# A change to a kernel

A Trainium2 kernel in raw Bass. Each change is traced through the code before it is run; then its result is given, and at the end why.

## The inputs

From the reference program:

~~~python
D_MODEL = 1024
BATCH = 1
SEQ = 256
DEPTH = 1
MEM_LEN = 256
MOBA_HEADS = 8
MOBA_HEAD_DIM = 64
MOBA_BLOCK = 256
MOBA_TOPK = 3
MOBA_Q_CHUNK = 32
RET_HEADS = 4
RET_QK_DIM = 128
RET_V_DIM = 128
RET_CHUNK = 128
ROPE_BASE = 10000.0
MEM_HEADS = 4
MEM_HEAD_DIM = 128
REL_BUCKETS = 32
REL_MAX_DIST = 2048
D_FF = 2816
CONV_WIDTH = 3
EPS = 1e-6
NEG_INF = -1e30
MOBA_W = MOBA_HEADS * MOBA_HEAD_DIM
RET_QK_W = RET_HEADS * RET_QK_DIM
RET_V_W = RET_HEADS * RET_V_DIM
MEM_W = MEM_HEADS * MEM_HEAD_DIM
IN_SIZES = (MOBA_W, MOBA_W, MOBA_W, RET_QK_W, RET_QK_W, RET_V_W, RET_V_W, MEM_W, D_MODEL, D_MODEL, D_MODEL)
IN_SPLIT_AT = tuple(int(s) for s in np.cumsum(IN_SIZES)[:-1])
D_IN = int(sum(IN_SIZES))
DEPTH_2 = 2
CHUNK = 64
RMS_EPS = 1e-6
M_HEADS = 4
M_HEAD_DIM = D_MODEL // 4
M_WIDTH = M_HEADS * M_HEAD_DIM
CONV_K = 4
P_GROUPS = 4
P_WINDOWS = (2, 4, 8, 16)
P_GROUP_DIM = D_MODEL // 4
P_WIDTH = P_GROUPS * P_GROUP_DIM
A_OUT_IN = M_WIDTH + P_WIDTH
C_HEADS = 8
def setup_inputs(seed=0):
    out = dict(first_inputs(seed))
    for name, value in second_inputs(seed + 1).items():
        if name != "x":
            out[name + "_2"] = value
    return out
def setup_inputs(seed=0):
    import zlib
    import numpy as np
    out = dict(_drawn_inputs(seed))
    spreads = {}
    factors = {'g_mix': 2.688,
     'ret_gn_gain': 5.795,
     'g_mem': 8.0,
     'g_ffn': 2.864,
     'conv_b': 2.73,
     'a_conv_b_2': 4.038,
     'a_head_norm_g_2': 7.662,
     'a_skip_2': 8.0,
     'c_norm_g_2': 8.0,
     'c_q_norm_g_2': 8.0,
     'c_kv_norm_g_2': 8.0,
     'c_qn_g_2': 8.0,
     'c_kn_g_2': 8.0}
    for name, (base, spread) in spreads.items():
        noise = np.random.default_rng([zlib.crc32(name.encode()), seed]).standard_normal(out[name].shape)
        drawn = base * np.exp(spread * noise) if base else spread * noise
        out[name] = jnp.asarray(drawn.astype(out[name].dtype))
    for name, factor in factors.items():
        out[name] = (out[name] * factor).astype(out[name].dtype)
    return out
~~~

## The kernel

This version passes the check below. Parts that the changes do not touch are left out, as marked.

~~~python
from contextlib import ExitStack
import numpy as np
import concourse.bass as bass
from concourse import mybir
F32 = mybir.dt.float32
F32R = mybir.dt.float32r
I32 = mybir.dt.int32
ALU = mybir.AluOpType
ACT = mybir.ActivationFunctionType
AX = mybir.AxisListType.X
P = 128
D = 1024
S = 256
T = S // P
KB = D // P
PIECE = 2048
RING = 3
EPS = 1e-6
SEED = float(0x5f3759df - (1 << 30) - (1 << 22))
NEG = -1e30
FF = 2816
FB = FF // P
# ... lines 23 to 28 stand in the diff
    ("wout", 4, 2, "res"), ("up", 22, 22, "dve"), ("down", 11, 2, "res"),
    ("xp", 4, 2, "dve"), ("zp", 4, 4, "dve"), ("pool", 1, 4, "dve"), ("xm", 4, 4, "dve"),
    ("om", 4, 2, "act"), ("zm", 4, 4, "dve"), ("wv", 1, 2, "act"), ("wq", 1, 4, "act"),
    ("wk", 1, 4, "act"), ("aout", 8, 2, "res"),
    ("cu", 4, 2, "act"), ("ukv", 2, 4, "act"), ("uq", 3, 3, "act"), ("cz", 4, 2, "dve"),
# ... lines 34 to 37 left out
def plan():
# ... lines 39 to 41 left out
    for name, np_, nc_, owner in PHASES:
        first[name] = (at, len(chunks))
        for c in range(nc_):
# ... lines 45 to 49 left out
            elif name in ("down", "aout", "cout"):
                end, inside = at + np_ - 1, False
            elif name in CROSSED:
# ... lines 53 to 60 left out
def p0(name):
    return FIRST[name][0]
def c0(name):
    return FIRST[name][1]
# ... lines 65 to 103 left out
LATE_SPLIT = (p0("up"), p0("xp") - 1, p0("xp"), p0("xp") + 1, p0("cu") - 1, p0("cu"), p0("cu") + 1)
PARTED = p0("cu") + 3
JOBS = [head_at(n) for n in range(MOBA0, MEM0 + MEM_H)]
def job(kind, h):
    return JOBS.index((kind, h))
SMAX = [j for j in range(len(JOBS)) if JOBS[j][0] != "ret"]
TURNED = [j for j in range(len(JOBS)) if JOBS[j][0] != "moba" or JOBS[j][1] % 2 == 0]
def program(nc, ins, out):
    ctx = ExitStack()
    with ctx:
        def sb(name, shape, dt=F32):
            return ctx.enter_context(nc.sbuf_tensor(name, shape, dt))
        def sem(name):
            return ctx.enter_context(nc.semaphore(name))
        def overlay(size, *groups):
            made = []
            for group in groups:
                with ExitStack() as own:
                    made.append([own.enter_context(nc.sbuf_tensor(*g)) for g in group])
            sb(f"overlay_{groups[0][0][0]}", [P, size // 4], F32)
            return made
# ... lines 125 to 136 stand in the diff
            [("sq", [P, 2, T, 2, 512], F32)])
        [[tok], [hthi, htlo, gbuf, ubuf, gfin],
         [ybhi, yblo, om, xmhi, xmlo, zm, xc], [_1, _2, _3, q_ml, k_ml],
         [_4, _5, _6, wsum_p, _20, zp, xpc, wsum],
         [cz, qn_c, qp_c, kn_c, v_c, kpe, cu, cqhi, cqlo], [_7, _8, _9, _10, _11, _12, ohi, olo]] = overlay(
            57344,
            [("tok", [P, 14, T, 512], F32)],
            [("hthi", [P, FB, S], F32R), ("htlo", [P, FB, S], F32R),
             ("gbuf", [P, 2, 2, S], F32), ("ubuf", [P, 2, 2, S], F32), ("gfin", [P, D], F32)],
            [("ybhi", [P, KB, S], F32R), ("yblo", [P, KB, S], F32R), ("om", [P, T, D], F32),
             ("xmhi", [P, KB, S], F32R), ("xmlo", [P, KB, S], F32R), ("zm", [P, KB, S], F32),
             ("xc", [P, KB, S], F32)],
            [("f1", [P, PIECE], F32), ("f2", [P, PIECE], F32), ("f3", [P, PIECE], F32),
             ("q_ml", [P, KB, S], F32), ("k_ml", [P, KB, S], F32)],
            [("f4", [P, PIECE], F32), ("f5", [P, PIECE], F32), ("f6", [P, PIECE], F32),
             ("wsum_p", [P, 2, 2, PAD + S], F32), ("f20", [P, PIECE - 4 * (PAD + S)], F32), ("zp", [P, KB, S], F32),
             ("xpc", [P, KB, PAD + S], F32), ("wsum", [P, 2, 2, PAD + S], F32)],
# ... lines 154 to 160 left out
        [[xn], [qk_t, prob]] = overlay(
# ... lines 162 to 164 left out
        [[bias, decay, rcos, rsin, onehot, brows], [dm, icnt, _21, mtri, mmla, invf, _13, rows, csin, ccos, ang, kpr]] = overlay(
# ... lines 166 to 168 left out
            [("dm", [P, ML_H, TRI], F32), ("icnt", [P, 4, POOL_W], F32), ("under_mtri", [P, 448], F32),
             ("mtri", [P, S], F32), ("mmla", [P, TRI], F32),
             ("invf", [P, 32], F32), ("under_rows", [P, ML_H, P], F32),
# ... lines 172 to 183 left out
        rrow = sb("rrow", [P, S])
# ... lines 185 to 191 left out
        wgate = sb("wgate", [P, KB, 8])
        wghi = sb("wghi", [P, KB, 8], F32R)
        wglo = sb("wglo", [P, KB, 8], F32R)
# ... lines 195 to 198 left out
        qss = sb("qss", [P, T, MLA_H])
        kpss = sb("kpss", [P, T])
        rqk = sb("rqk", [P, 2, T, MLA_H])
        pe_k2 = pe_t[:, :, :].rearrange("p a (b m) -> p a b m", b=2)
        def pe_k(h):
# ... lines 204 to 210 stand in the diff
        s_lo = sem("lo_ready")
        s_mm = sem("piece_multiplied")
        s_part = sem("chunk_in_piece_multiplied")
        s_emptied = {"act": sem("chunk_emptied_by_act"), "dve": sem("chunk_emptied_by_dve"),
                     "res": sem("residual_added")}
        s_res = s_emptied["res"]
# ... lines 217 to 258 left out
        s_ot, s_ohi, s_olo, s_cz, s_co, s_out = (sem(n) for n in (
            "mla_o_turned", "mla_o_hi", "mla_o_lo", "mla_z_multiplied", "mla_out_multiplied", "out_ready"))
        s_lpt, s_kz = sem("mla_pe_turned"), sem("mla_pe_zeroed")
        s_lt, s_ltq, s_ltp, s_ls, s_lse, s_lx, s_lp, s_lpe, s_lo_, s_ln = (sem(n) for n in (
            "mla_turned", "mla_qk_copied", "mla_pe_copied", "mla_scored", "mla_biased", "mla_probs",
# ... lines 264 to 269 stand in the diff
        s_md = sem("max_rows_moved")
        s_mskip = sem("ml_skip_scaled")
        s_memset = sem("memset")
        s_store = sem("out_stored")
        rows_out = nc.dram_tensor("bias_row", (MOBA_H, TRI), F32, kind="Internal").ap()
        m_rows = nc.dram_tensor("max_rows", (ML_H, S), F32, kind="Internal").ap()
# ... lines 276 to 280 left out
        def wait_chunk(eng, c):
            _, _, piece, part = CHUNKS[c]
            if part is None:
                eng.wait_ge(s_mm, piece + 1)
            else:
                eng.wait_ge(s_part, part)
        def chunk_free(eng, c):
            if c >= 0:
                eng.wait_ge(s_emptied[CHUNKS[c][0]], CHUNKS[c][1])
        FOUR = [c0(name) + n for name in ("pool", "wq", "wk") for n in (2, 3)]
        def bank(c, t=0):
            return G[2 * (c % 2) + (1 if c in FOUR else t)]
# ... lines 293 to 295 left out
        DEST = {"yr": (x1hi, x1lo, 4), "ym": (x0hi, x0lo, 4), "merged": (x0hi, x0lo, 0),
                "ffn": (x1hi, x1lo, 0), "ml": (x0hi, x0lo, 0), "mla": (x0hi, x0lo, 0),
# ... lines 298 to 328 left out
        def out_bank(t, h):
            return G[2 * ((c0("cz") + t) % 2) + h]
# ... lines 331 to 335 left out
        def rs_col(name, t):
            n = 2 * SUMS.index(name) + t
            return rstd[:, n:n + 1]
        block = ctx.enter_context(nc.Block())
        @block.sync
        def _(sp):
            def memory(n):
                sp.dma_start(memt[:, 2 * n:2 * n + 2, :].rearrange("p k s -> p (k s)"),
                             ins["memt"][:, n * 2 * S:n * 2 * S + 2 * S]).then_inc(s_memt[n], 16)
# ... lines 345 to 365 left out
            sp.dma_start(xt[:, 0:4, :].rearrange("p k s -> p (k s)"), ins["xt"][:, 0:4 * S]).then_inc(s_xt[0], 16)
            next_piece(4)
            sp.dma_start(xt[:, 4:8, :].rearrange("p k s -> p (k s)"), ins["xt"][:, 4 * S:8 * S]).then_inc(s_xt[1], 16)
# ... lines 369 to 386 left out
        def _(pe):
            mm = nc.tensor.matmul
            def passes(o, xh, xl, wh, wl, start, stop):
                mm(o, xh, wh, start=start, stop=False)
                mm(o, xh, wl, start=False, stop=False)
                return mm(o, xl, wh, start=False, stop=stop)
            def passes_t(o, xh, xl, wh, wl, start, stop):
                mm(o, wh, xh, start=start, stop=False)
                mm(o, wh, xl, start=False, stop=False)
                return mm(o, wl, xh, start=False, stop=stop)
            def piece_ready(p):
                pe.wait_ge(s_lo, p + 1)
            def tokens_piece(p, xh, xl, kbs, banks, width, first, last, mid=None):
                r = p % RING
                for t in range(T):
                    ts = slice(t * P, t * P + P)
                    for j, kb in enumerate(kbs):
                        ws = slice(j * width, (j + 1) * width)
                        i = passes(banks[t][:, 0:width], xh[:, kb, ts], xl[:, kb, ts],
                                   whi[:, r, ws], wlo[:, r, ws],
                                   first and j == 0, last and j == len(kbs) - 1)
                    if t == 0 and mid:
                        mid()
                return i
            def channels_block(r, xh, xl, kbs, off, stride, o):
                for j, kb in enumerate(kbs):
# ... lines 413 to 418 stand in the diff
                for i in which:
                    for t in ts:
                        if name in ("ffn", "mla"):
                            wait_residual(pe, TURNED_FROM[name], i // 2, t)
                        if name == "ml":
# ... lines 424 to 429 left out
                    if name == "merged":
                        chunk_free(pe, c0("br") + 4 + i // 2)
                    if name == "ckv":
                        chunk_free(pe, c0("cu"))
                    if name == "cq":
                        chunk_free(pe, c0("cu") + 1)
                    if base + i >= 1:
                        pe.wait_ge(s_tlo, base + i if name in ("yr", "ym") else base)
                    if name == "mla":
                        pe.wait_ge(s_mya, ML_H)
# ... lines 440 to 448 left out
            def row_tile(n):
                pe.wait_ge(s_diag, n)
                for t in range(T):
                    i = mm(A[0][:, t * P:t * P + P], ones[:, :], junk[:, t * P:t * P + P], start=True, stop=True)
                i.then_inc(s_rm, 1)
            def crossed_channels(p, name, i_):
                c = c0(name) + i_ % 2
                if i_ < 2:
                    chunk_free(pe, c - 2)
                r = p % RING
                for b in range(4):
                    for j in range(4):
                        kb = 4 * (i_ // 2) + j
                        ws = slice(j * 512 + b * P, j * 512 + b * P + P)
                        i = passes_t(bank(c, b // 2)[:, b % 2 * S:b % 2 * S + S], x0hi[:, kb, :], x0lo[:, kb, :],
                                     whi[:, r, ws], wlo[:, r, ws], kb == 0 and b % 2 == 0, kb == KB - 1 and b % 2 == 1)
                return i
            def crossed_piece(p, name, i_, width, mid=None):
                c = c0(name) + i_ % 2
                if i_ < 2:
                    chunk_free(pe, c - 2)
                r = p % RING
                for t in range(T):
                    ts = slice(t * P, t * P + P)
                    for j in range(4):
                        kb = 4 * (i_ // 2) + j
                        ws = slice(j * width, j * width + width)
                        i = passes(bank(c, t)[:, 0:width], x0hi[:, kb, ts], x0lo[:, kb, ts],
                                   whi[:, r, ws], wlo[:, r, ws], kb == 0, kb == KB - 1)
# ... lines 478 to 482 left out
            def k_major(p, name, i_, h, t, src, first, last):
                ts = slice(t * P, t * P + P)
                for j, (xh, xl, kb) in enumerate(src):
                    ws = slice(j * D + h * 512, j * D + h * 512 + 512)
                    i = passes(bank(c0(name) + h, t)[:, :], xh[:, kb, ts], xl[:, kb, ts],
                               whi[:, p % RING, ws], wlo[:, p % RING, ws], first and j == 0, last and j == 1)
# ... lines 489 to 498 left out
            def last_two(p, name, i_):
# ... lines 500 to 508 left out
                i.then_inc(s_mm, 1)
                turn("ml" if name == "down" else "mla", (0, 1))
                for t in range(T):
                    i = k_major(p + 1, name, i_ + 1, 1, t, b, False, True)
                    i.then_inc(*((s_kt, 1) if t == 0 else (s_mm, 1)))
            def first_two_up(p):
# ... lines 515 to 527 left out
                for n in range(2):
# ... lines 529 to 532 left out
                    i.then_inc(s_mm, 1)
            def half_block(p, n, b, kb):
                r = (p + n) % RING
                ws = slice(b * P + kb * 2 * P, b * P + kb * 2 * P + P)
# ... lines 537 to 627 left out
            def head_weigh(p):
# ... lines 629 to 645 left out
                else:
                    pe.wait_ge(s_jpe, SMAX.index(j) + 1)
# ... lines 648 to 655 left out
            def rel_rows():
# ... lines 657 to 659 left out
                mm(A[3][0:MOBA_H, 0:TRI], relb[0:33, :], onehot[0:33, :], start=True, stop=True).then_inc(s_rb, 1)
# ... lines 661 to 666 left out
            def gate_shift():
                pe.wait_ge(s_gg, 1)
                mm(A[1][0:4, S:2 * S], ident[0:8, 4:8], rows[0:8, 0, :], start=True, stop=True).then_inc(s_gt, 1)
# ... lines 670 to 694 left out
            def ml_step(p):
# ... lines 696 to 698 left out
                pe.wait_ge(s_mp, min(e, ML_H))
# ... lines 700 to 783 left out
            def z_unit(e, mid=None):
# ... lines 785 to 792 left out
                for j in range(4):
# ... lines 794 to 796 left out
                    ws = slice(j * 512, j * 512 + 512)
                    i = passes(bank(c, t)[:, :], x0hi[:, kb, ts], x0lo[:, kb, ts], whi[:, p % RING, ws],
                               wlo[:, p % RING, ws], kb == 0, kb == KB - 1)
                if t == 1:
                    i.then_inc(s_mm, 1)
            def out_unit(e, mid=None):
# ... lines 803 to 810 left out
                for h in range(2):
                    if h and mid:
                        mid()
                    for j in range(2):
                        kb = 2 * i_ + j
                        ws = slice(j * D + h * 512, j * D + h * 512 + 512)
# ... lines 817 to 820 left out
                if t == 1 and i_ < 3:
                    i.then_inc(s_mm, 1)
# ... lines 823 to 847 left out
            def first_pieces():
                for p in range(4):
                    o = [bank(p // 2, t) for t in range(T)]
                    for half in range(2):
# ... lines 852 to 856 left out
                        for t, kb, ws in order_:
                            mm(o[t][:, :], x1hi[:, kb, t * P:t * P + P], whi[:, p % RING, ws], start=kb == 0, stop=False)
                        pe.wait_ge(s_lo if half else s_lo0, p + 1)
                        for t, kb, ws in order_:
                            mm(o[t][:, :], x1hi[:, kb, t * P:t * P + P], wlo[:, p % RING, ws], start=False, stop=False)
                        pe.wait_ge(s_inlo, pair + 1)
                        for t, kb, ws in order_:
                            i = mm(o[t][:, :], x1lo[:, kb, t * P:t * P + P], whi[:, p % RING, ws], start=False,
                                   stop=kb == KB - 1)
                    i.then_inc(s_mm, 1)
            keep_awake()
            first_pieces()
            for p in range(4, Z0):
# ... lines 870 to 895 left out
                if p in (p0("up") + 1, p0("down") + 10, p0("aout") + 7):
                    continue
# ... lines 898 to 905 left out
                elif name in CROSSED:
# ... lines 907 to 909 left out
                elif (name, i_) == ("up", 0):
                    first_two_up(p)
                    continue
                elif (name, i_) in (("down", 9), ("aout", 6)):
                    last_two(p, name, i_)
                    continue
                elif name in ("memkv", "qkv", "z", "om"):
                    xh, xl = (x1hi, x1lo) if name == "memkv" else (x0hi, x0lo)
                    c = c0(name) + i_ // 2
                    if i_ % 2 == 0:
                        chunk_free(pe, c - 2)
                    i = tokens_piece(p, xh, xl, range(4 * (i_ % 2), 4 * (i_ % 2) + 4),
                                     (bank(c, 0), bank(c, 1)), 512, i_ % 2 == 0, i_ % 2 == 1)
                elif name == "br":
# ... lines 924 to 926 left out
                            pe.wait_ge(s_yalo, 4)
                        else:
                            pe.wait_ge(s_tlo, sum(fills(("yr", "ym")[i_ // 2 - 1])[:2]))
                    chunk_free(pe, c - 2)
                    xh, xl = (x0hi, x0lo) if i_ >= 4 else (x1hi, x1lo)
# ... lines 932 to 937 stand in the diff
                    chunk_free(pe, c - (4 if name == "xm" and i_ < 2 else 2))
                    for b in range(2):
                        i = channels_block(r, xh, xl, range(KB), b * P, 2 * P,
                                           bank(c)[:, b * S:b * S + S])
                elif name in ("down", "aout"):
                    c = c0(name)
                    src = k_source(name, i_)
                    for h in range(2):
                        if i_ == 0:
                            chunk_free(pe, c - 2 + h)
                        for t in range(T):
                            i = k_major(p, name, i_, h, t, src, i_ == 0, False)
                elif name in ("pool", "wq", "wk"):
                    for g in range(4):
                        c = c0(name) + g
                        chunk_free(pe, c - (2 if g < 2 and name != "wk" else 4))
                        if name == "pool":
                            pe.wait_ge(s_mixlo, g + 1)
                            xh, xl = x1hi, x1lo
                        else:
                            pe.wait_ge(s_xclo, 4)
                            xh, xl = x1hi, x1lo
                        for d in range(2):
                            i = channels_block(r, xh, xl, (2 * g, 2 * g + 1), g * 512 + d * P, S,
                                               bank(c)[:, d * S:d * S + S])
# ... lines 963 to 968 left out
                elif name == "wv":
                    pe.wait_ge(s_xmlo, 4)
                    for pair in range(2):
                        c = c0(name) + pair
                        chunk_free(pe, c - 2)
                        for t in range(T):
                            for h in (2 * pair, 2 * pair + 1):
                                for j in range(2):
                                    ws = slice(h * 512 + j * S, h * 512 + j * S + S)
                                    o = bank(c, t)[:, (h % 2) * S:(h % 2) * S + S]
                                    ts = slice(t * P, t * P + P)
                                    i = passes(o, xmhi[:, 2 * h + j, ts], xmlo[:, 2 * h + j, ts],
                                               whi[:, r, ws], wlo[:, r, ws], j == 0, j == 1)
                        if pair == 0:
                            i.then_inc(s_part, 1)
                elif name == "uq":
                    c = c0(name) + i_
                    chunk_free(pe, c - 2)
                    for t in range(T):
                        ts = slice(t * P, t * P + P)
                        for j in range(3):
                            ws = slice(j * 512, j * 512 + 512)
                            i = passes(bank(c, t)[:, :], cqhi[:, 2 + j, ts], cqlo[:, 2 + j, ts],
                                       whi[:, r, ws], wlo[:, r, ws], j == 0, j == 2)
                elif name == "ukv":
                    for n in range(2):
                        c = c0(name) + 2 * i_ + n
                        chunk_free(pe, c - 2)
                        for t in range(T):
                            ts = slice(t * P, t * P + P)
                            for j in range(2):
                                ws = slice(j * D + n * 512, j * D + n * 512 + 512)
                                i = passes(bank(c, t)[:, :], cqhi[:, j, ts], cqlo[:, j, ts],
                                           whi[:, r, ws], wlo[:, r, ws], j == 0, j == 1)
                        if n == 0:
                            i.then_inc(s_part, 1)
                i.then_inc(s_mm, 1)
            mla_tail()
        @block.scalar
        def _(act):
# ... lines 1009 to 1013 left out
            def split(p):
# ... lines 1015 to 1017 left out
                if p >= RING:
                    act.wait_ge(s_mm, p - RING + 1)
                nc.scalar.copy(whi[:, p % RING, :], raw[:, p % RING, :]).then_inc(s_hi, 1)
# ... lines 1021 to 1040 left out
            def square(name, h, t):
# ... lines 1042 to 1047 left out
                dst = xn[:, t, c] if name in ("ffn", "mla") else sq[:, int(name == "ml"), t, h, :]
# ... lines 1049 to 1051 left out
            def row_copy(n):
                act.wait_ge(s_rm, n)
                nc.scalar.copy(rrow[:, :], A[0][:, 0:S]).then_inc(s_rrow, 1)
# ... lines 1055 to 1113 left out
            def split_half(p, h):
                r = p % RING
                act.wait_ge(s_piece[r] if h or p >= 2 else s_half_piece[p], 16 * (p // RING + 1))
                if p >= RING:
                    act.wait_ge(s_mm, p - RING + 1)
                nc.scalar.copy(whi[:, r, h * D:h * D + D], raw[:, r, h * D:h * D + D])\
                    .then_inc(s_hi if h else s_hi0, 1)
            def turn_hi(name, which):
                base, _, kbs = fills(name)
                hi, _, d0 = DEST[name]
                act.wait_ge(s_mm, FREE[name])
                for i in which:
                    if i == 2 and name in FREE_2:
                        act.wait_ge(s_mm, FREE_2[name])
# ... lines 1128 to 1138 left out
            def rel_copy():
                act.wait_ge(s_rb, 1)
                nc.scalar.copy(brows[0:MOBA_H, :], A[3][0:MOBA_H, 0:TRI]).then_inc(s_rbs, 1)
# ... lines 1142 to 1146 left out
            def head_act(p):
                if head_at(p - 2) and head_at(p - 2)[0] != "ret":
# ... lines 1149 to 1152 left out
                    nc.scalar.copy(prob_t[:, n % 2, 0:w], A[2][:, 0:w]).then_inc(s_jpe, 1)
                if head_at(p - 3) and head_at(p - 3)[0] == "moba" and head_at(p - 3)[1] % 2:
                    h = head_at(p - 3)[1]
                    act.wait_ge(s_yo, h // 2 + 1)
                    act.wait_ge(s_mm, p0("qkv"))
                    nc.scalar.copy(x1hi[:, h // 2, :], A[3][:, 0:S]).then_inc(s_yahi, 1)
# ... lines 1159 to 1176 left out
            def ml_act(p):
# ... lines 1178 to 1188 left out
                for h in {3: (0,), 4: (1,), 5: (2, 3)}.get(e, ()):
                    act.wait_ge(s_mya, h + 1)
                    act.wait_ge(s_mm, p0("aout"))
# ... lines 1192 to 1200 left out
            def xc_act(p):
# ... lines 1202 to 1210 left out
                if 0 <= i < 4:
                    act.wait_ge(s_silu, i + 1)
                    if i == 0:
                        act.wait_ge(s_mm, p0("xm"))
# ... lines 1215 to 1258 left out
            def z_tanh(n):
                act.wait_ge(s_csqr, 4)
                act.wait_ge(s_mm, Z0 + 2 * n + 2)
# ... lines 1262 to 1265 left out
            def mla_o_hi(h):
                act.wait_ge(s_ot, h + 1)
                if h == 0:
                    act.wait_ge(s_mm, Z0)
                nc.scalar.activation(ohi[:, h, :], A[0][:, 0:S], ACT.Copy, scale=0.5).then_inc(s_ohi, 1)
            def mla_pe_copies(k):
                act.wait_ge(s_lpt, k + 1)
                src = A[2 if k == 1 else 3]
                nc.scalar.copy(pe_q[:, k, 0:S], src[:, 0:S])
                nc.scalar.copy(pe_k(2 * k)[0:64, :], src[0:64, S:2 * S])
                nc.scalar.copy(pe_k(2 * k + 1)[64:128, :], src[64:128, S:2 * S]).then_inc(s_ltp, 1)
            def mla_tail():
# ... lines 1278 to 1281 left out
                for e in range(14):
# ... lines 1283 to 1286 left out
                    if 2 <= e < MLA_H + 2:
                        act.wait_ge(s_lp, e - 1)
                        nc.scalar.copy(prob_t[:, e % 2, 0:TRI], A[2][:, 0:TRI]).then_inc(s_lpe, 1)
# ... lines 1290 to 1304 left out
            def empty(p, late):
                for c, (owner, number, end, part) in enumerate(CHUNKS):
                    if end != p:
                        continue
                    name = [n for n, *_ in PHASES if c0(n) <= c][-1]
                    if late != (name in ("up", "xm", "zp", "zm")):
                        continue
# ... lines 1312 to 1316 left out
                    if name in ("up", "xm", "zp", "zm"):
                        chunk_free(act, c)
                    if name in ("memkv", "qkv", "z"):
                        slot = {"memkv": (8, 9), "qkv": range(8), "z": (10, 11, 12, 13, 1, 2)}[name][n]
                        if (name, n) == ("qkv", GR):
                            for t in range(T):
                                i = nc.scalar.activation(tok[:, 11, t, :], bank(c, t)[:, :], ACT.Tanh,
                                                         scale=hrstd[:, HALF["mix"], t:t + 1])
                            i.then_inc(s_tanh, 1)
                            continue
                        if n == 0 and name != "z":
                            act.wait_ge(s_rs, RS[{"memkv": "mem", "qkv": "mix"}[name]])
                        if name == "z" and n == 1:
                            chunk_free(act, c0("qkv") + GR)
# ... lines 1331 to 1334 left out
                        for t in range(T):
                            if name == "z":
                                done = nc.scalar.activation(tok[:, slot, t, :], bank(c, t)[:, :], ACT.Tanh,
                                                            scale=hrstd[:, HALF["mix"], t:t + 1])
                            else:
                                done = nc.scalar.activation(tok[:, slot, t, :], bank(c, t)[:, :], ACT.Copy,
                                                            scale=rs_col("mem" if name == "memkv" else "mix", t))
                    elif name == "up":
                        kind, i = n % 2, n // 2
# ... lines 1344 to 1349 stand in the diff
                                                     bias=pcol("conv_b", blk), scale=pcol("conv_w", 88 + blk))
                        o.then_inc(s_cv, 1)
                    elif name == "xm":
                        for b in range(2):
                            blk = 2 * n + b
                            nc.scalar.activation(xc[:, blk, :], prob[:, n % 2, b * S:b * S + S], ACT.Identity,
                                                 bias=pcol("a_conv_b", blk), scale=pcol("a_conv_w", 24 + blk))
                        nc.scalar.copy(xmhi[:, 2 * n:2 * n + 2, :].rearrange("p k s -> p (k s)"),
                                       prob[:, n % 2, :]).then_inc(s_cv, 1)
                    elif name in ("zp", "zm"):
                        dst, z = prob_t, (zp if name == "zp" else zm)
                        if n >= 2:
                            act.wait_ge(s_zd, (0 if name == "zp" else 4) + n - 1)
                        nc.scalar.activation(dst[:, n % 2, :],
                                             z[:, 2 * n:2 * n + 2, :].rearrange("p k s -> p (k s)"),
                                             ACT.Tanh, scale=0.5).then_inc(s_tanh, 1)
                    elif name == "om":
# ... lines 1367 to 1369 left out
                        for t in range(T):
                            done = nc.scalar.activation(om[:, t, n * 512:n * 512 + 512], bank(c, t)[:, :],
                                                        ACT.Tanh, scale=hrstd[:, HALF["ml"], t:t + 1])
                    elif name == "wv":
                        for t in range(T):
                            done = nc.scalar.copy(v_ml[:, t, 2 * n:2 * n + 2, 0:S],
                                                  bank(c, t)[:, :].rearrange("p (h d) -> p h d", d=S))
                    elif name in ("wq", "wk"):
                        dst = (q_ml if name == "wq" else k_ml)[:, 2 * n:2 * n + 2, :]
                        if name == "wq" and n == 0:
                            act.wait_ge(s_mm, p0("wv") + 1)
                        done = nc.scalar.activation(dst.rearrange("p k s -> p (k s)"), bank(c)[:, :],
                                                    ACT.Copy, scale=1.0 if name == "wq" else 1.0 / 16)
                    elif name == "cu":
# ... lines 1384 to 1386 left out
                        for t in range(T):
                            done = nc.scalar.activation(cu[:, t, a:a + CUW[n]], bank(c, t)[:, 0:CUW[n]],
                                                        ACT.Copy, scale=rs_col("mla", t))
                    elif name == "uq":
                        if n == 0:
                            act.wait_ge(s_rs, RS["cq"])
                        dst = (qp_c[:, :, :, :], qn_c[:, :, 0:4, :], qn_c[:, :, 4:8, :])[n]
                        for t in range(T):
                            done = nc.scalar.activation(dst[:, t].rearrange("p h d -> p (h d)"), bank(c, t)[:, :],
                                                        ACT.Copy, scale=rs_col("cq", t))
                    elif name == "ukv":
                        if n == 0:
                            act.wait_ge(s_rs, RS["ckv"])
                        dst = (kn_c, kn_c, v_c, v_c)[n][:, :, 4 * (n % 2):4 * (n % 2) + 4, :]
                        for t in range(T):
                            done = nc.scalar.activation(dst[:, t].rearrange("p h d -> p (h d)"), bank(c, t)[:, :],
                                                        ACT.Copy, scale=rs_col("ckv", t))
                    if owner == "act":
                        done.then_inc(s_emptied["act"], 1)
# ... lines 1406 to 1412 left out
            split_half(1, 0)
            input_hi("mem", (3,))
            split_half(1, 1)
            act.dma_start(relb[0:32, :], ins["rel_bias"]).then_inc(s_rel, 16)
            act.dma_start(onehot[:, :], ins["onehot"]).then_inc(s_onehot, 16)
# ... lines 1418 to 1423 stand in the diff
                elif p not in LATE_SPLIT and p > 0:
                    split(p + 2)
                empty(p - 1, True)
                if p == 2:
                    act.dma_start(xres[:, :, :].rearrange("p t d -> p (t d)"), ins["x"]).then_inc(s_x, 16)
# ... lines 1429 to 1442 left out
                if p == 20:
                    act.wait_ge(s_gat, 16)
                    nc.scalar.copy(wghi[:, :, :], wgate[:, :, :]).then_inc(s_gh, 1)
# ... lines 1446 to 1453 left out
                if p == p0("up"):
                    act.dma_start(gfin[:, :], ins["gfin"]).then_inc(s_gfin, 16)
                    for dst, src in ((icnt[:, :, :].rearrange("p g s -> p (g s)"), "icnt"),
                                     (mtri[:, :], "mtri"), (mmla[:, :], "mmla"), (invf[:, :], "invf")):
                        act.dma_start(dst, ins[src]).then_inc(s_c2, 16)
                gates_act(p)
                i = p - p0("up")
                if 3 < i < 25 and i % 2 == 0:
                    act.wait_ge(s_h, (i - 2) // 2)
                    k = i - 4
                    nc.scalar.copy(hthi[:, k:k + 2, :], ubuf[:, (k // 2) % 2, :, :]).then_inc(s_hhi, 1)
# ... lines 1465 to 1470 left out
                if p0("zp") <= p < p0("pool"):
                    b = p - p0("zp")
                    act.wait_ge(s_mixm, b + 1)
                    nc.scalar.copy(x1hi[:, 2 * b:2 * b + 2, :], xpc[:, 2 * b:2 * b + 2, PAD:PAD + S]).then_inc(s_mixhi, 1)
                if p == p0("pool") + 1:
                    for g in range(4):
                        chunk_free(act, c0("pool") + g)
                        nc.scalar.copy(ybhi[:, 2 * g:2 * g + 2, :].rearrange("p k s -> p (k s)"),
# ... lines 1479 to 1488 left out
        def _(dve):
# ... lines 1490 to 1500 left out
            def split(p):
# ... lines 1502 to 1504 left out
                V.tensor_tensor(wlo[:, p % RING, :], raw[:, p % RING, :],
                                whi[:, p % RING, :].bitcast(F32), ALU.subtract).then_inc(s_lo, 1)
# ... lines 1507 to 1534 left out
            def summed(name):
                dve.wait_ge(s_ss, SUMS.index(name) + 1)
# ... lines 1537 to 1561 left out
            def residual(name, h, t):
# ... lines 1563 to 1568 left out
                V.tensor_tensor(x, bank(c, t)[:, :], x, ALU.add).then_inc(s_res, 1)
# ... lines 1570 to 1639 left out
            def tanh_gate(name, n):
                dve.wait_ge(s_tanh, (1 if name == "zp" else 5) + n + 1)
                dst, th = (zp if name == "zp" else zm), prob_t
# ... lines 1643 to 1665 left out
            def pool_dve(p):
# ... lines 1667 to 1670 left out
                if p0("zp") <= p < p0("pool"):
                    b = p - p0("zp")
                    dve.wait_ge(s_mixhi, b + 1)
                    V.tensor_tensor(x1lo[:, 2 * b:2 * b + 2, :], xpc[:, 2 * b:2 * b + 2, PAD:PAD + S],
                                    x1hi[:, 2 * b:2 * b + 2, :].bitcast(F32), ALU.subtract).then_inc(s_mixlo, 1)
# ... lines 1676 to 1797 left out
            def gates_dve(p):
                q = p - p0("xp")
                if q == 4:
                    dve.wait_ge(s_gm, 1)
                    dve.wait_ge(s_rrow, 2)
                    V.tensor_tensor(rows[0:8, 0, :], A[1][0:8, 0:S], rrow[0:8, :], ALU.mult).then_inc(s_gg, 1)
# ... lines 1804 to 1903 left out
            def mla_pe_k():
                sq = junk[:, 0:P].rearrange("p (t d) -> p t d", t=T)
# ... lines 1906 to 1978 left out
            def z_gate(n):
# ... lines 1980 to 1983 left out
                i.then_inc(s_emptied["dve"], 1)
            def mla_tail():
# ... lines 1986 to 1988 left out
                for e in range(14):
                    if e in (3, 7):
                        dve.wait_ge(s_emptied["dve"], CHUNKS[c0("cz") + (e - 3) // 4][1])
# ... lines 1992 to 2021 left out
            def empty(p):
                for c, (owner, number, end, part) in enumerate(CHUNKS):
                    if end != p or owner != "dve":
                        continue
# ... lines 2026 to 2028 left out
                    if name == "qkv":
                        dve.wait_ge(s_tanh, 1)
                        for t in range(T):
                            i = V.scalar_tensor_tensor(tok[:, 6, t, :], tok[:, 11, t, :], 1.0, bank(c, t)[:, :],
                                                       ALU.add, ALU.mult)
                    elif name == "br":
                        br, half_ = divmod(n, 2)
                        zs = ((10, 11), (12, 13), (1, 2))[br][half_]
                        chunk_free(dve, c0("z") + 2 * br + half_)
                        for t in range(T):
                            i = V.scalar_tensor_tensor(tok[:, zs, t, :], tok[:, zs, t, :], 1.0, bank(c, t)[:, :],
# ... lines 2040 to 2044 left out
                    elif name == "xp":
# ... lines 2046 to 2049 left out
                        for t in range(T):
                            k = 4 * n + 2 * t
                            i = V.tensor_tensor(xpc[:, k:k + 2, PAD:PAD + S],
                                                bank(c, t)[:, :].rearrange("p (b s) -> p b s", b=2),
                                                rrow[:, :].unsqueeze(1).broadcast_to([P, 2, S]), ALU.mult)
                    elif name in ("up", "xm", "zp", "zm"):
                        if n == 0 and name == "up":
                            dve.wait_ge(s_rrow, 1)
                        if n >= 2 and name in ("up", "xm"):
                            dve.wait_ge(s_tap if name == "up" else s_tapx, n - 1)
                        dst = {"up": lambda: u_up[:, n % 2, :, :],
# ... lines 2061 to 2066 stand in the diff
                        dve.wait_ge(s_zd, n + 1)
                        for b in range(2):
                            blk = 2 * n + b
                            i = V.scalar_tensor_tensor(ybt[:, n, b * S:b * S + S], bank(c)[:, b * S:b * S + S],
                                                       hc(4 + blk), zp[:, blk, :], ALU.mult, ALU.mult)
                    i.then_inc(s_emptied["dve"], 1)
# ... lines 2073 to 2082 left out
            for p in range(Z0):
# ... lines 2084 to 2089 left out
                if p >= ML0 + ML_H:
# ... lines 2091 to 2095 left out
                elif p == 1:
                    split_half(3, 0)
                    split_half(3, 1)
                elif p not in LATE_SPLIT and p > 0 and p != p0("pool"):
                    split(p + 2)
                head_divide(p)
                if p < ML0 + ML_H:
# ... lines 2103 to 2146 left out
        def _(pool):
# ... lines 2148 to 2160 left out
            pool.dma_start(scratch.rearrange("h (p n) -> h p n", p=P),
                           rows_out.unsqueeze(1).broadcast_to([MOBA_H, P, TRI])).then_inc(s_rbd, 16)
# ... lines 2163 to 2213 left out
            pool.dma_start(m_rows, rows[0:ML_H, 2, :]).then_inc(s_md, 16)
            pool.wait_ge(s_md, 16)
            pool.dma_start(dm[:, :, 0:S], m_rows.unsqueeze(0).broadcast_to([P, ML_H, S])).then_inc(s_md, 16)
# ... lines 2217 to 2222 left out
            Q.tensor_tensor(dm[:, :, S:TRI], dm[:, :, S:TRI],
                            mtri[:, 0:P].unsqueeze(1).broadcast_to([P, ML_H, P]), ALU.add).then_inc(s_mw, 1)
            pool.wait_ge(s_mm, p0("zm") + 4)
            Q.memset(v_ml[:, :, :, S:S + 1], 1.0).then_inc(s_vones, 1)
# ... lines 2227 to 2244 left out
            for k in range(2):
# ... lines 2246 to 2251 left out
                Q.tensor_tensor(qpe[:, :, hs_, 32:64], tmp[:, 2], tmp[:, 3], ALU.add).then_inc(s_cpe, 1)
# ... lines 2253 to 2376 left out
~~~

## The check

Each version is built for the chip and then run in the instruction-level simulator with its race detector on. The run must end, and the outputs must be finite and agree with the reference within bounds. A version can fail by a data race, a semaphore race, a deadlock, NaN or inf, wrong values, a read of memory that it has not written, or a refusal by the build. The simulator fills memory that was never written with NaN and refuses most reads of bytes that still belong to an earlier tile.

## Change 1, to the kernel above

~~~diff
--- before.py
+++ after.py
@@ -23,6 +23,7 @@
 MOBA_H, RET_H, MEM_H, ML_H, MLA_H = 8, 4, 4, 4, 8
 TRI = 384
 POOL_W = 16
+SIDES = list(range(2, 22))
 PAD = POOL_W // 2
 PHASES = [
     ("memkv", 4, 2, "act"), ("qkv", 16, 8, "mix"), ("z", 12, 6, "act"), ("br", 6, 6, "dve"),
@@ -125,12 +126,12 @@
         raw = sb("raw", [P, RING, PIECE])
         whi = sb("whi", [P, RING, PIECE], F32R)
         wlo = sb("wlo", [P, RING, PIECE], F32R)
-        [[x0hi, x0lo], [_x0, xt], [u_up], [v_ml]] = overlay(
+        [[x0hi, x0lo], [_x0, xt], [u_up, u_lo], [v_ml]] = overlay(
             16384, [("x0hi", [P, KB, S], F32R), ("x0lo", [P, KB, S], F32R)],
             [("under_xt", [P, PIECE], F32), ("xt", [P, KB, S], F32)],
-            [("u_up", [P, 2, 2, S], F32)], [("v_ml", [P, T, ML_H, S + 1], F32)])
-        [[x1hi, x1lo], [_x2, pe_t, qpe], [pe_q], [_x1, memt], [sq]] = overlay(
-            16384, [("x1hi", [P, KB, S], F32R), ("x1lo", [P, KB, S], F32R)],
+            [("u_up", [P, 2, 2, S], F32), ("u_lo", [P, 2, S], F32)], [("v_ml", [P, T, ML_H, S + 1], F32)])
+        [[x1hi, x1lo], [x1], [_x2, pe_t, qpe], [pe_q], [_x1, memt], [sq]] = overlay(
+            16384, [("x1hi", [P, KB, S], F32R), ("x1lo", [P, KB, S], F32R)], [("x1", [P, 2, KB, S], F32R)],
             [("under_pe_t", [P, PIECE], F32), ("pe_t", [P, 2, 4 * P], F32), ("qpe", [P, T, MLA_H, 64], F32)],
             [("pe_q", [P, 4, 4 * P], F32)],
             [("under_memt", [P, PIECE], F32), ("memt", [P, KB, S], F32)],
@@ -204,7 +205,8 @@
             return pe_q[:, h, S:2 * S] if h < 4 else pe_k2[:, h // 2 - 2, h % 2, :]
         hm = [qk_t[:, i, :].rearrange("p (t d) -> p t d", t=T) for i in range(2)]
         ybt = om[:, :, :].rearrange("p t (n s) -> p (t n) s", s=512)
-        G = [ctx.enter_context(nc.psum_tensor(f"gemm{i}", [P, 512], F32)) for i in range(4)]
+        PAIRS = [ctx.enter_context(nc.psum_tensor(f"gemm{i}", [P, 2, 512], F32)) for i in range(2)]
+        G = [PAIRS[i // 2][:, i % 2, :] for i in range(4)]
         A = [ctx.enter_context(nc.psum_tensor(f"head{i}", [P, 512], F32)) for i in range(4)]
         s_piece = [sem(f"piece_loaded{i}") for i in range(RING)]
         s_hi = sem("hi_ready")
@@ -264,6 +266,7 @@
             "mla_probs_turned", "mla_probs_copied", "mla_weighed", "mla_done"))
         s_gat = sem("gate_weights_loaded")
         s_rc = sem("rotary_loaded")
+        s_side, s_scaled = sem("up_side_copied"), sem("up_scaled")
         s_zero, s_wsum = sem("zeros_ready"), sem("window_sums_ready")
         s_hm = sem("ml_h_gated")
         s_vones = sem("value_ones_ready")
@@ -413,6 +416,12 @@
                     ws = slice(off + j * stride, off + j * stride + P)
                     i = passes_t(o, xh[:, kb, :], xl[:, kb, :], whi[:, r, ws], wlo[:, r, ws],
                                  j == 0, j == len(kbs) - 1)
+                return i
+            def both_sides(o, r, b):
+                for kb in range(KB):
+                    ws = slice(b * P + kb * 2 * P, b * P + kb * 2 * P + P)
+                    mm(o.rearrange("p (a s) -> p a s", a=2), whi[:, r, ws], x1[:, :, kb, :], start=kb == 0, stop=False)
+                    i = mm(o[:, 0:S], wlo[:, r, ws], x1[:, 0, kb, :], start=False, stop=kb == KB - 1)
                 return i
             def turn(name, which, ts=(0, 1)):
                 base, n, kbs = fills(name)
@@ -932,6 +941,11 @@
                     kb0 = 0 if i_ // 2 == 0 else 4
                     i = tokens_piece(p, xh, xl, range(kb0, kb0 + 4), (bank(c, 0), bank(c, 1)), 512,
                                      True, True, (lambda: turn("merged", (0, 1))) if i_ == 5 else None)
+                elif name == "up" and i_ in SIDES:
+                    c = c0(name) + i_
+                    chunk_free(pe, c - 2)
+                    for b in range(2):
+                        i = both_sides(bank(c, b), r, b)
                 elif name in ("up", "zp", "xm", "zm"):
                     xh, xl = (x1hi, x1lo) if name == "up" else (x0hi, x0lo)
                     c = c0(name) + i_
@@ -1344,6 +1358,8 @@
                         buf = (gbuf, ubuf)[kind][:, i % 2, :, :]
                         if i >= 2:
                             act.wait_ge(s_hlo, i - 1)
+                        if n in SIDES:
+                            act.wait_ge(s_scaled, SIDES.index(n) + 1)
                         for b in range(2):
                             blk = kind * FB + 2 * i + b
                             o = nc.scalar.activation(buf[:, b, :], u_up[:, n % 2, b, :], ACT.Identity,
@@ -1418,6 +1434,9 @@
             split_half(2, 0)
             split_half(2, 1)
             for p in range(Z0):
+                if p - 1 - p0("up") in SIDES:
+                    act.wait_ge(s_mm, p)
+                    nc.scalar.copy(u_lo[:, :, :], PAIRS[(c0("up") + p - 1 - p0("up")) % 2][:, :, S:2 * S])                        .then_inc(s_side, 1)
                 if p == 1:
                     split_half(3, 0)
                     split_half(3, 1)
@@ -2061,6 +2080,14 @@
                                "xm": lambda: prob[:, n % 2, :].rearrange("p (b s) -> p b s", b=2),
                                "zp": lambda: zp[:, 2 * n:2 * n + 2, :],
                                "zm": lambda: zm[:, 2 * n:2 * n + 2, :]}[name]()
+                        if name == "up" and n in SIDES:
+                            dve.wait_ge(s_side, SIDES.index(n) + 1)
+                            V.tensor_tensor(dst, PAIRS[c % 2][:, :, 0:S], u_lo[:, :, :],
+                                            ALU.add).then_inc(s_emptied["dve"], 1)
+                            chunk_free(dve, c)
+                            V.tensor_tensor(dst, dst, rrow[:, :].unsqueeze(1).broadcast_to([P, 2, S]),
+                                            ALU.mult).then_inc(s_scaled, 1)
+                            continue
                         i = V.tensor_tensor(dst, bank(c)[:, :].rearrange("p (b s) -> p b s", b=2),
                                             rrow[:, :].unsqueeze(1).broadcast_to([P, 2, S]), ALU.mult)
                     elif name == "pool":
~~~

### Trace

1. The hunks in order.
 - `SIDES = list(range(2, 22))`: up pieces 2 to 21, 20 of them.
 - Overlay of x0: adds `u_lo` [P,2,256] after `u_up`. Overlay of x1: adds a group `x1` [P,2,KB,S] F32R.
 - PSUM: `PAIRS`, two tensors of [P,2,512]; `G[i]` becomes a view of one bank.
 - Semaphores `s_side`, `s_scaled`.
 - PE: `both_sides`, and an up branch using `bank(c, 0)` and `bank(c, 1)`.
 - ACT: conv waits on `s_scaled`; a copy of PSUM columns 256:512 to `u_lo` at the top of the loop.
 - DVE: up emptying becomes an add, then a multiply by `rrow`.

2. Layout of the overlays. `x1hi` is 8*256*4 = 8192 bytes and `x1lo` another 8192. `x1` is 2*8*256*4 = 16384, so `x1[:,0]` covers `x1hi` and `x1[:,1]` covers `x1lo`, same kb order. The unpacking list has `[x1]` second, and the group is second. `u_up` is 4096 bytes, `u_lo` 2048, ending at 6144 of 16384. Neither overlay grows. PSUM remains 4 + 4 banks of 2 KiB. The total number of semaphores cannot be formed; two are added.

3. `x1` is never written under that name. Who writes its bytes? The ffn turning writes `x1hi` and `x1lo`, by `DEST` entry `"ffn": (x1hi, x1lo, 0)`, both F32R. The replaced branch read the same bytes at this place in the PE queue, as `xh, xl = (x1hi, x1lo) if name == "up"`. The dtype agrees with the writers'. The readiness waits stand in `first_two_up`, ahead of piece 2 in PE order; their lines are left out but unchanged. A check going by name rather than by bytes would be a residual risk; nothing printed shows one.

4. The matmul. The output is `o.rearrange("p (a s) -> p a s", a=2)`, 512 fp32, exactly one bank; moving `x1[:, :, kb, :]` is 2*256 = 512 columns, at the limit the Trainium skill gives for moving data. Stationary is 128 columns of `whi`. Weight offsets are `b*128 + kb*256`, what `channels_block` formed with `b * P` and stride `2 * P`.
 At kb 0 the start clears and overwrites all 512 columns. Then wlo by x hi accumulates into 0:256. After kb 7, columns 0:256 hold whi·xhi + wlo·xhi and 256:512 hold whi·xlo. Their sum is the three products of `passes_t`.
 Does the last `stop`, covering only half the bank, matter? The Trainium skill's PSUM page says last_mm behaves as 0x0, and `crossed_channels` likewise sets stop only on its second half. Nothing breaks.

5. Banks. `bank(c, b)` is `G[2*(c%2)+b]`, hence `PAIRS[c%2][:, b, :]`; up is not in `FOUR`. ACT uses `(c0("up") + p - 1 - p0("up")) % 2`, which is c%2 for n = p-1-p0(up). DVE uses `PAIRS[c % 2]`. All agree.
 The second bank of each pair is new to up. First trip, n=2: PE waits `chunk_free(pe, c - 2)`, up 0 emptied by DVE; wout's residual additions precede it on DVE. Earlier use of the odd bank is therefore finished. Middle, n=10: waits for chunk 8. Last, n=21: waits for 19. Then down h=0 waits for up 20 and h=1 for up 21.

6. When may a pair be rewritten? DVE's add reads `PAIRS[c % 2][:, :, 0:S]` and increments `s_emptied["dve"]`. It waited `s_side` of index+1, so ACT's read of columns 256:512 ended earlier. Both reads are covered by the one increment. ACT and DVE do not meet in the bank for the same reason; the other pair takes PE's next chunk. A read over two banks is legal by the skill's errata page.

7. Is `u_lo`, single-buffered, overwritten too early? In iteration p ACT copies chunk n, then `empty(p - 1, True)` reaches the same n and waits `s_scaled` at index+1. That is DVE's second instruction, behind `chunk_free(dve, c)` which waits on the add. So the copy for n+1 in iteration p+1 follows the read of n. For n=2: s_side 1, s_scaled 1; n=21: both 20.

8. `u_lo` against x0hi: bytes 4096 to 6144 are kb 4 and 5 of `x0hi`. The merged data there is last read by wout. ACT's first copy waits `s_mm >= p0(up)+3`, beyond wout. The later ml turning by ACT comes after ACT has waited `s_scaled` 20. `v_ml` is later still. Ordered.

9. DVE pair of instructions. The add has one PSUM and one SBUF input. The first write to `dst` keeps `dve.wait_ge(s_tap ..., n - 1)`. The in-place multiply needs the add complete: the add's increment brings the count to `CHUNKS[c][1]`, and `chunk_free` waits on just that. `continue` skips the common increment, so there is one per chunk and the numbers stay true.
 Who reads `u_up` with only the emptied count? ACT conv now also waits `s_scaled`. The taps' lines are left out; they add onto conv's output, so conv's `s_cv` should precede them.

10. Deadlock. ACT's new wait at iteration p is `s_mm >= p`. The following `split(p + 2)` waits `s_mm` at p+2-3+1 = p, the same value, so PE is not asked for more. `LATE_SPLIT` members lie outside p0(up)+3 to p0(up)+22. DVE waits for `s_side` n, posted at the top of ACT iteration p; ACT then waits for `s_scaled` n, which needs nothing further from ACT. Another ACT wait, `act.wait_ge(s_h, (i - 2) // 2)`, concerns pairs ending at n = i-3; chunk i-1's `s_side` has already been posted then. The position of DVE's `empty` call is left out, so this rests on it handling chunks no further ahead than that. No cycle is visible.

11. `G` as views: `bank(c)[:, :]`, `[:, 0:width]` and rearrangements apply to an AP as before. `u_lo` is [P,2,S] like ACT's PSUM source.

12. No fault is found. The riskiest new access is the reuse of `u_lo` and of the half-read pair; `act.wait_ge(s_scaled, SIDES.index(n) + 1)` and `dve.wait_ge(s_side, SIDES.index(n) + 1)` close them. The remaining doubt is the left-out DVE order and reading `x1` under a new name. The version is expected to pass.

Verdict before the run: it passes the check (chance of passing: 79 in 100).

### Result

The version read memory that it had not written, or went out of bounds.

~~~text
RuntimeError: Attempt to read data for sbuf tensor x1 (id: 19) accessed memory that's potentially conflicting with
  - x1hi (line 123, 
~~~

## Trying a fix

The message refuses a read made as `x1` (id 19) because its bytes potentially conflict with `x1hi`, to which line 123 belongs; the list is cut after that. The ffn turn writes `x1hi` and `x1lo` through `DEST`, and nothing writes `x1`. `both_sides` then reads `x1[:, :, kb, :]`. Both spans are 16384 bytes at one place, but the overlay group `("x1", [P, 2, KB, S], F32R)` allocates another tensor, so the bytes still belong to the earlier tensors. Step 3 named this doubt and let it pass. The repair must give writers and readers one tensor. Making `x1hi` and `x1lo` views of `x1` does so at the declaration and keeps the 512-column matmul. `G` over `PAIRS` already has that form; `u_lo` is written and read under its own name.

~~~diff
--- before.py
+++ after.py
@@ -131,10 +131,11 @@
             [("under_xt", [P, PIECE], F32), ("xt", [P, KB, S], F32)],
             [("u_up", [P, 2, 2, S], F32), ("u_lo", [P, 2, S], F32)], [("v_ml", [P, T, ML_H, S + 1], F32)])
-        [[x1hi, x1lo], [x1], [_x2, pe_t, qpe], [pe_q], [_x1, memt], [sq]] = overlay(
-            16384, [("x1hi", [P, KB, S], F32R), ("x1lo", [P, KB, S], F32R)], [("x1", [P, 2, KB, S], F32R)],
+        [[x1], [_x2, pe_t, qpe], [pe_q], [_x1, memt], [sq]] = overlay(
+            16384, [("x1", [P, 2, KB, S], F32R)],
             [("under_pe_t", [P, PIECE], F32), ("pe_t", [P, 2, 4 * P], F32), ("qpe", [P, T, MLA_H, 64], F32)],
             [("pe_q", [P, 4, 4 * P], F32)],
             [("under_memt", [P, PIECE], F32), ("memt", [P, KB, S], F32)],
             [("sq", [P, 2, T, 2, 512], F32)])
+        x1hi, x1lo = x1[:, 0, :, :], x1[:, 1, :, :]
         [[tok], [hthi, htlo, gbuf, ubuf, gfin],
          [ybhi, yblo, om, xmhi, xmlo, zm, xc], [_1, _2, _3, q_ml, k_ml],
~~~

Every write through `x1hi` or `x1lo` now writes `x1`, so the read in `both_sides` meets bytes of its own tensor. Addresses and the 16384-byte total stay the same, and no wait changes. The printed uses slice both names, which a view allows; a left-out use that needs a tensor rather than a view would fail the build. `memt` and `pe_t` now overlap the larger tensor, harmless if ownership goes by bytes. A fault in the new semaphore order could still be hidden. Chance of passing: 84 in 100.

The patched version passed the check.

The pass confirms that sharing one tensor satisfies the check, and the check finds no second fault behind the refused read; nothing was run on a chip. The patch moves no byte and changes no instruction's order or wait: it quiets the check by correcting the declaration, while the program does the same as before. It adds no ordering and gives up nothing of the change. No other printed place reads live bytes under a second tensor's name.

## Why change 1 failed

The deciding rule is the check's own: it "refuses most reads of bytes that still belong to an earlier tile". Ownership goes with the tensor that wrote the bytes, so equal address, dtype and order do not make a second overlaid tensor a valid name for live data. A view of the writer's tensor is one. Before the change, the up branch read through `xh, xl = (x1hi, x1lo)`, the writers' own names.

On a chip the aliased read would fetch the intended bytes, since an operand is a start address with steps and counts, as the Trainium skill's SBUF page says. Only the checker objects; not run on a chip.

The trace in hindsight. Step 3 went wrong. It saw that "`x1` is never written under that name", then asked who writes the bytes, in which dtype and behind which waits, and passed on with "A check going by name rather than by bytes would be a residual risk; nothing printed shows one." The check's own text did show one. The overlay's unpacking list, with `[x1hi, x1lo]` and `[x1]` as separate groups, together with `DEST` and `x1[:, :, kb, :]`, gave owner and reader before the run.

Step 2 has the byte layout right; it is step 3 that treats equal bytes, dtype and order as enough. Step 12 names the reuse of `u_lo` and of the half-read pair as the riskiest access and leaves the new name as a remaining doubt, the wrong order. The bank, semaphore and matmul reasoning of steps 4 to 10 is not contradicted: the patched version keeps those lines and passes.

To carry over. When a change adds an overlaid tensor as another name for live bytes, check that the bytes are written through that same tensor, or a view of it, before it is read; matching address, dtype and order do not satisfy a simulator that tracks which tensor owns the bytes.
